# A change to a kernel

A Trainium2 kernel in raw Bass. Each change is traced through the code before it is run; then its result is given, and at the end why.

## The inputs

From the reference program:

~~~python
D_MODEL = 1024
BATCH = 1
SEQ = 512
DEPTH = 2
DEC_BATCH = 8
DEC_SEQ = 4
PAST_LEN = 4096
PAGE_SIZE = 128
ML_HEADS = 4
ML_DK = 64
ML_DV = 64
ML_W = ML_HEADS * ML_DV
GD_HEADS = 4
GD_DK = 128
GD_DV = 128
GD_KW = GD_HEADS * GD_DK
GD_VW = GD_HEADS * GD_DV
GD_CONV = 4
GD_CONV_CH = 2 * GD_KW + GD_VW
HG_HEADS = 4
HG_DK = 64
HG_DV = 64
HG_W = HG_HEADS * HG_DV
MIX_W = ML_W + GD_VW + HG_W
D_FF = -(-8 * D_MODEL // (3 * 256)) * 256
CHUNK = 64
EPS = 1e-6
NEG = -1e30
IN_SIZES = (ML_HEADS * ML_DK, ML_HEADS * ML_DK, ML_W, ML_W, ML_HEADS, ML_HEADS,
            GD_KW, GD_KW, GD_VW, GD_VW, GD_HEADS, GD_HEADS,
            HG_HEADS * HG_DK, HG_HEADS * HG_DK, HG_W, HG_W)
IN_WIDTH = sum(IN_SIZES)
kernel_name = 'hymba_style_mlstm_gdn_hgrn2_step'
_drawn_inputs = setup_inputs
def setup_inputs(seed: int = 0) -> dict:
    key = jax.random.key(seed)
    ks = jax.random.split(key, 24)
    f32 = jnp.float32
    def nrm(k, shape, scale):
        return jax.random.normal(k, shape, f32) * scale
    dt = jnp.exp(jax.random.uniform(ks[14], (DEPTH, GD_HEADS), f32, math.log(1e-3), math.log(0.1)))
    return {
        'x_prompt': nrm(ks[0], (BATCH, SEQ, D_MODEL), 1.0),
        'x_sample': nrm(ks[1], (DEC_BATCH, DEC_SEQ, D_MODEL), 1.0),
        'state_mlstm_C': nrm(ks[2], (DEPTH, DEC_BATCH, ML_HEADS, ML_DK, ML_DV), 0.1),
        'state_mlstm_n': jnp.abs(nrm(ks[3], (DEPTH, DEC_BATCH, ML_HEADS, ML_DK), 0.1)),
        'state_mlstm_m': nrm(ks[4], (DEPTH, DEC_BATCH, ML_HEADS), 0.5),
        'state_gdn_S': nrm(ks[5], (DEPTH, DEC_BATCH, GD_HEADS, GD_DK, GD_DV), 0.1),
        'state_gdn_conv': nrm(ks[6], (DEPTH, DEC_BATCH, GD_CONV - 1, GD_CONV_CH), 1.0),
        'state_hgrn_S': nrm(ks[7], (DEPTH, DEC_BATCH, HG_HEADS, HG_DK, HG_DV), 0.3),
        'norm1_w': 1.0 + nrm(ks[8], (DEPTH, D_MODEL), 0.02),
        'w_in': nrm(ks[9], (DEPTH, D_MODEL, IN_WIDTH), D_MODEL ** -0.5),
        'ml_i_bias': nrm(ks[10], (DEPTH, ML_HEADS), 0.1),
        'ml_f_bias': 3.0 + 3.0 * jax.random.uniform(ks[11], (DEPTH, ML_HEADS), f32),
        'ml_norm_w': 1.0 + nrm(ks[12], (DEPTH, ML_DV), 0.02),
        'gd_conv_w': nrm(ks[13], (DEPTH, GD_CONV, GD_CONV_CH), GD_CONV ** -0.5),
        'gd_A_log': jnp.log(jax.random.uniform(ks[15], (DEPTH, GD_HEADS), f32, 1.0, 16.0)),
        'gd_dt_bias': dt + jnp.log(-jnp.expm1(-dt)),
        'gd_norm_w': 1.0 + nrm(ks[16], (DEPTH, GD_DV), 0.02),
        'hg_lower_bounds': nrm(ks[17], (DEPTH, HG_HEADS * HG_DK), 0.1),
        'hg_norm_w': 1.0 + nrm(ks[18], (DEPTH, HG_DV), 0.02),
        'w_out': nrm(ks[19], (DEPTH, MIX_W, D_MODEL), MIX_W ** -0.5),
        'norm2_w': 1.0 + nrm(ks[20], (DEPTH, D_MODEL), 0.02),
        'w_gate_up': nrm(ks[21], (DEPTH, D_MODEL, 2 * D_FF), D_MODEL ** -0.5),
        'w_down': nrm(ks[22], (DEPTH, D_FF, D_MODEL), D_FF ** -0.5),
        'final_norm_w': 1.0 + nrm(ks[23], (D_MODEL,), 0.02),
    }
def setup_inputs(seed=0):
    import zlib
    import numpy as np
    out = dict(_drawn_inputs(seed))
    spreads = {}
    factors = {'ml_norm_w': 13.414,
     'gd_norm_w': 12.957,
     'hg_norm_w': 7.52,
     'norm2_w': 2.942,
     'final_norm_w': 8.462}
    for name, (base, spread) in spreads.items():
        noise = np.random.default_rng([zlib.crc32(name.encode()), seed]).standard_normal(out[name].shape)
        drawn = base * np.exp(spread * noise) if base else spread * noise
        out[name] = __import__('jax').numpy.asarray(drawn.astype(out[name].dtype))
    for name, factor in factors.items():
        out[name] = (out[name] * factor).astype(out[name].dtype)
    return out
~~~

## The kernel

This version passes the check below. Parts that the changes do not touch are left out, as marked.

~~~python
from contextlib import ExitStack, contextmanager
import numpy as np
import concourse.bass as bass
from concourse import mybir
F32 = mybir.dt.float32
F32R = mybir.dt.float32r
U32 = mybir.dt.uint32
ALU = mybir.AluOpType
ACT = mybir.ActivationFunctionType
AX = mybir.AxisListType
P = 128
D, SEQ, DEPTH, NSEQ, DSEQ = 1024, 512, 2, 8, 4
SAMP = NSEQ * DSEQ
TOK = SEQ + SAMP
HALF = TOK // 2
NT = SEQ // P + 1
H = 4
DKM, DKG, DKH = 64, 128, 64
CONV = 4
GT = 3 * H * DKG // P
KT = D // P
FF = 2816
FT = FF // P
MIX = H * (DKM + DKG + DKH)
EPS = 1e-6
# ... lines 26 to 28 left out
ML_QK, ML_VO, GD_QKV, GD_G, HG_QF, HG_IG = 0, 512, 1032, 2568, 3088, 3600
GROUP = 520
# ... lines 31 to 33 left out
LI, LF, GG, BETA = 0, 4, 8, 12
# ... lines 35 to 38 left out
def constants():
    s, t = np.meshgrid(np.arange(P), np.arange(P), indexing="ij")
    parts, at, n = [], {}, 0
    def put(name, a):
        nonlocal n
        at[name] = (n, a.shape[1])
# ... lines 45 to 71 left out
    sig = Signals(nc)
# ... lines 73 to 79 left out
def tile_rows(i):
    return SAMP if i == NT - 1 else P
class Memory:
    def __init__(self, nc, stack, const_at, n_const):
# ... lines 84 to 88 left out
        self.top = 0
        self.bank = [stack.enter_context(nc.psum_tensor(f"bank{i}", [P, 512], F32)) for i in range(8)]
# ... lines 91 to 93 left out
        self.hT_at = self.top
        self.hT = self.take(KT, TOK)
# ... lines 96 to 100 left out
        self.gdS = self.take(GT, NSEQ, CONV - 1 + DSEQ)
# ... lines 102 to 105 left out
        self.tokp = self.take(NT, 3, GROUP)
        self.act = self.view(work, FT, TOK)
        self.top, tokp_end = work + FT * TOK, self.top
        self.down_slab = self.take(SLOTS, 512)
        self.sq_sum, self.sq_spare = (self.view(self.top + i * TOK, TOK) for i in range(2))
        self.silu = self.take(4, HALF)
        self.rstd2 = self.take(TOK)
# ... lines 113 to 119 stand in the diff
        self.final_w = self.take(KT)
        self.mcol = self.take(4)
        self.mcol_s = self.take(4)
        self.S_gd = self.take(H, 1, DKG)
        self.m_ml = self.take(H, 1)
        assert self.top <= self.arena
# ... lines 126 to 131 left out
    def open_area(self):
        with self.tensor([ARENA], F32) as t:
            self.area = t
            at = self.words - 4 * (DKM + 1 + DKH)
# ... lines 136 to 147 left out
    def take(self, *shape):
        ap = self.view(self.top, *shape)
        self.top += int(np.prod(shape))
        assert self.top <= self.words
        return ap
    def c(self, name, rows=P):
        at, n = self.const_at[name]
        return self.const[0:rows, at:at + n]
def layer_rows(m):
# ... lines 157 to 166 stand in the diff
    with phase(nc) as (sig, block):
        @block.sync
        def _(sp):
            sp.dma_start(m.const, d["consts"]).then_inc(sig["const_loaded"], 16)
            for i in range(NT):
                src = d["x_prompt"][0, i * P:(i + 1) * P, :] if i < NT - 1 else \
                    d["x_sample"].rearrange("b t n -> (b t) n")
                sp.dma_start(xt[0:tile_rows(i), i, :], src).then_inc(sig[f"x{i}_loaded"], 16)
            sp.dma_start(lbr[0:2 * DEPTH, :],
# ... lines 176 to 181 stand in the diff
        @block.tensor
        def _(pe):
            pe.wait_ge(sig["const_loaded"], 16)
            pe.wait_ge(sig["bounds_loaded"], 16)
            pe.transpose(m.bank[0][:, 0:2 * DEPTH], lbr[0:2 * DEPTH, :], m.c("ident", 2 * DEPTH)[:, 0:2 * DEPTH]
                         ).then_inc(sig["bounds_turned"], 1)
            for i in range(NT):
                n = tile_rows(i)
                pe.wait_ge(sig[f"x{i}_loaded"], 16)
                for g in range(2):
# ... lines 192 to 194 left out
                    for k in range(4):
                        kt = 4 * g + k
                        mm = pe.transpose(m.bank[1 + u % 6][:, k * n:(k + 1) * n], xt[0:n, i, kt * P:(kt + 1) * P],
                                          m.c("ident", n)[:, 0:n])
# ... lines 199 to 204 stand in the diff
            dve.wait_ge(sig["bounds_turned"], 1)
            dve.tensor_copy(pr, b).then_inc(sig["bounds"], 1)
            dve.wait_ge(sig["bounds"], 1)
            dve.tensor_tensor(mx, pr[:, 0:2], pr[:, 2:4], ALU.max).then_inc(sig["bounds"], 1)
            dve.wait_ge(sig["bounds"], 2)
            for l in range(DEPTH):
# ... lines 211 to 225 left out
            for i in range(NT):
# ... lines 227 to 229 left out
                for step, left in enumerate((4, 2, 1)):
                    if step > 0:
                        dve.wait_ge(sig["halved"], 2 * i + step)
                    out = m.sq_sum[:, i * P:i * P + n].unsqueeze(1) if left == 1 else x[:, 0:left, 0:n]
                    dve.tensor_tensor(out, x[:, 0:left, 0:n], x[:, left:2 * left, 0:n], ALU.add
# ... lines 235 to 240 stand in the diff
            act.wait_ge(sig["bounds_shifted"], DEPTH)
            act.activation(pr, m.lb, ACT.Exp).then_inc(sig["bounds_exp"], 1)
            for i in range(NT):
                n = tile_rows(i)
# ... lines 245 to 254 left out
def three_passes(pe, out, wH, wL, hH, hL, first, last):
    pe.matmul(out, wH, hH, start=first, stop=False)
    pe.matmul(out, wH, hL, start=False, stop=False)
    return pe.matmul(out, wL, hH, start=False, stop=last)
def rows_of(w, one, k, cols):
    return w[one, k * P:(k + 1) * P, cols].rearrange("o p n -> (o p) n")
class Slabs:
    def __init__(self, sig, raw, high, low):
        self.sig, self.raw, self.highs, self.lows = sig, raw, high, low
        self.slots = raw.shape[1]
    def all_free(self, pe):
        for s in range(self.slots):
            pe.sem_inc(self.sig[f"slot{s}_used"], 1)
    def all_split(self, dve):
        for s in range(self.slots):
            dve.sem_inc(self.sig[f"slot{s}_split"], 1)
    def load(self, sp, s, n, src, width=512):
        sp.wait_ge(self.sig[f"slot{s}_split"], n + 1)
        dst = self.raw[:, s, 0:width]
        if len(src.shape) == 3:
            dst = dst.rearrange("p (g n) -> p g n", g=src.shape[1])
        sp.dma_start(dst, src).then_inc(self.sig[f"slot{s}_loaded"], 16)
    def high(self, act, s, n, width=512, freed=None):
        act.wait_ge(self.sig[f"slot{s}_loaded"], 16 * n + 16)
        act.wait_ge(*(freed or (self.sig[f"slot{s}_used"], n + 1)))
        act.copy(self.highs[:, s, 0:width], self.raw[:, s, 0:width]).then_inc(self.sig[f"slot{s}_high"], 1)
    def low(self, dve, s, n, width=512):
        dve.wait_ge(self.sig[f"slot{s}_high"], n + 1)
        dve.tensor_tensor(self.lows[:, s, 0:width], self.raw[:, s, 0:width],
                          self.highs[:, s, 0:width].bitcast(F32), ALU.subtract
                          ).then_inc(self.sig[f"slot{s}_split"], 1)
    def wait(self, pe, s, n):
        pe.wait_ge(self.sig[f"slot{s}_split"], n + 2)
    def used(self, s):
        return self.sig[f"slot{s}_used"]
HALF_OF = (slice(0, HALF), slice(HALF, TOK))
def norm_square(act, m, sig, k, sq):
    act.activation(sq, m.x[:, k], ACT.Square).then_inc(sig["squares"], 1)
def norm_sum(dve, m, sig, k, sq):
    if k < KT:
# ... lines 295 to 297 left out
        total, more = sq[k % 2], sq[k]
    else:
        dve.wait_ge(sig["square_sum"], KT - 2)
        total, more = sq[0], sq[1]
    dve.tensor_tensor(total, total, more, ALU.add).then_inc(sig["square_sum"], 1)
def norm_total(pe, m, sig, total):
    for half in range(2):
        pe.matmul(m.bank[half][:, 0:HALF], m.c("ones"), total[:, HALF_OF[half]], start=True, stop=True
                  ).then_inc(sig["total"], 1)
def norm_rstd(act, m, sig, rstd):
    for half in range(2):
        act.wait_ge(sig["total"], half + 1)
        act.activation(rstd[:, HALF_OF[half]], m.bank[half][:, 0:HALF], ACT.Ln, scale=1.0 / D, bias=EPS
                       ).then_inc(sig["rstd_ln"], 1)
    act.wait_ge(sig["rstd_ln"], 2)
    act.activation(rstd, rstd, ACT.Exp, scale=-0.5).then_inc(sig["rstd"], 1)
class Moving:
    def __init__(self, sig, made, high, low):
        self.sig, self.made, self.highs, self.lows = sig, made, high, low
    def high(self, act, k, wait=True):
        if wait:
            act.wait_ge(self.sig["h_made"], k + 1)
        act.copy(self.highs[:, k], self.made[:, k]).then_inc(self.sig["h_high"], 1)
    def low(self, dve, k, base=0):
        dve.wait_ge(self.sig["h_high"], base + k + 1)
        dve.tensor_tensor(self.lows[:, k], self.made[:, k], self.highs[:, k].bitcast(F32), ALU.subtract
                          ).then_inc(self.sig["h_split"], 1)
def norm_apply(dve, m, sig, h, w, rstd, behind, base=0):
    dve.wait_ge(sig["rstd"], 1)
    for k in range(KT + 1):
        if k < KT:
            dve.scalar_tensor_tensor(out=h.made[:, k], in0=m.x[:, k], scalar=w[:, k:k + 1], in1=rstd,
                                     op0=ALU.mult, op1=ALU.mult).then_inc(sig["h_made"], 1)
        if k > 0:
            h.low(dve, k - 1, base)
            behind(k - 1)
def feature_group(pe, m, sig, slabs, h, n, g, h_base=None, begin=0):
    for k in range(begin, KT):
        slabs.wait(pe, k, n)
        if h_base is not None:
            pe.wait_ge(sig["h_split"], h_base + k + 1)
        for b in range(8):
            t, half = b // 2, b % 2
            if k == 0:
                pe.wait_ge(sig["first_banks_read" if b < 4 else "last_banks_read"], 4 * g + b % 4 + 1)
            tile = slice(t * P, (t + 1) * P)
            mm = three_passes(pe, m.bank[b][:, 0:HALF], slabs.highs[:, k, tile], slabs.lows[:, k, tile],
                              h.highs[:, k, HALF_OF[half]], h.lows[:, k, HALF_OF[half]], k == 0, k == KT - 1)
            if k == KT - 1:
                mm.then_inc(sig["bank_done"], 1)
            elif b == 7:
# ... lines 349 to 373 stand in the diff
    END = NT - 1
    units, flat_units = [], [(n, p) for n in range(len(FLAT)) for p in range(NT)]
    while flat_units:
        at = len(units)
        units.append(("norm", at // 4 - 1) if at in (4, 8, 12, 16) else ("flat", flat_units.pop(0)))
    norm_sq = [m.view(bufs_at + i * SEQ, SEQ) for i in range(2)]
    low_part = m.view(bufs_at + 2 * SEQ, GROUP)
# ... lines 381 to 384 left out
    with parts, phase(nc) as (sig, block):
        def tensor(shape, dtype):
            return parts.enter_context(m.tensor(shape, dtype))
        slabs = Slabs(sig, tensor([KT, GROUP], F32), tensor([KT, GROUP], F32R), tensor([KT, GROUP], F32R))
        h = Moving(sig, made, tensor([KT, TOK], F32R), tensor([KT, TOK], F32R))
# ... lines 390 to 406 stand in the diff
            for key, name, n in (("ibias", "ml_i_bias", 4), ("fbias", "ml_f_bias", 4), ("negA", "gd_A_log", 4),
                                 ("dtb", "gd_dt_bias", 4), ("mlw", "ml_norm_w", 64), ("hgw", "hg_norm_w", 64),
                                 ("gdw", "gd_norm_w", 128)):
                sp.dma_start(rows[key], bc(d[name][one, :], P, n)).then_inc(sig["small_loaded"], 16)
            for n, c0 in enumerate((ML_QK, HG_QF) + tuple(c0 for _, c0, _ in FLAT)):
                for k in range(KT):
# ... lines 413 to 431 stand in the diff
                feature_group(pe, m, sig, slabs, h, g, g)
            for u, (kind, what) in enumerate(units, FIRST):
                pe.wait_ge(sig["first_banks_read" if u % 4 < 2 else "last_banks_read"],
                           2 * (u // 4 * 2 + u % 2) + 2)
                if kind == "norm":
                    for half in range(2):
                        pe.wait_ge(sig["norm_squares"], 2 * what + half + 1)
                        pe.matmul(m.bank[2 * (u % 4) + half][:, :], m.c("ones"), norm_sq[half], start=True, stop=True
                                  ).then_inc(sig["bank_done"], 1)
# ... lines 441 to 443 left out
                w2 = FLAT[n][2] // 2
                n_tok, tokens = tile_rows(i), slice(i * P, i * P + tile_rows(i))
                for k in range(KT):
                    if p == 0:
                        slabs.wait(pe, k, NF + n)
                    for half in range(2):
                        cols = slice(half * w2, (half + 1) * w2)
# ... lines 451 to 461 left out
                        if k == KT - 1:
                            mm.then_inc(sig["bank_done"], 1)
                        elif p == END and half == 1:
                            mm.then_inc(slabs.used(k), 1)
        def evacuate(eng, copy, mine):
# ... lines 467 to 478 stand in the diff
            def plain(g, to):
                features(g, lambda t: to[:, t, 0:SEQ], lambda t: to[:, t, SEQ:])
            def sample_unit(u, place, w2):
# ... lines 482 to 504 stand in the diff
                    return
                if (u % 4) // 2 != mine:
                    return
# ... lines 508 to 515 stand in the diff
            mine_behind = 1 - mine
            def step(g, evac):
                for k in range(6):
                    split(k, g + 1)
# ... lines 520 to 531 left out
            def deltanet():
# ... lines 533 to 535 left out
            def others():
# ... lines 537 to 539 left out
                for u, (kind, what) in enumerate(units, FIRST):
# ... lines 541 to 544 left out
                    place, _, width = FLAT[n]
# ... lines 546 to 556 left out
        def _(act):
            def convolve(t):
# ... lines 559 to 561 left out
            def norm(u, a):
# ... lines 563 to 570 left out
            def activations(n, p):
                if (n, p) == (0, 2):
                    act.wait_ge(sig["first_banks_read"], 4 + 4 * NF)
                    act.wait_ge(sig["last_banks_read"], 4 + 4 * NF)
                    act.activation(m.hgF[:, 0:2, :], m.hgF[:, 0:2, :], ACT.Silu)
                    act.activation(m.hgF[:, 2:4, :], m.hgF[:, 2:4, :], ACT.Sigmoid)
                elif p == 1 and n > 0:
                    act.wait_ge(sig["first_banks_read"], banks_read(False, last_unit(n - 1)))
                    act.wait_ge(sig["last_banks_read"], banks_read(True, last_unit(n - 1)))
                    if n == 1:
                        act.wait_ge(sig["sample_added"], 1)
# ... lines 582 to 586 left out
            def squares(a):
                if 2 * a >= 2 * H:
                    return
                for half in range(2):
                    if a > 0:
                        act.wait_ge(sig["normed"], 2 * a - 1 + half)
                    act.activation(norm_sq[half], m.gdF[:, 2 * a + half, CONV - 1:], ACT.Square
# ... lines 594 to 622 stand in the diff
                    dve.wait_ge(sig[f"conv{b}_stored"], t // 2)
                for tap in range(CONV):
                    src, w = m.gdF[:, t, tap:tap + SEQ], taps[:, tap, t:t + 1]
                    if tap == 0:
                        dve.tensor_scalar(acc[b], src, w, None, ALU.mult).then_inc(sig[f"conv{b}"], 1)
# ... lines 628 to 631 left out
            def norm(u, a):
                for half in range(2) if a >= 0 else ():
                    t = 2 * a + half
                    dve.wait_ge(sig["inverse_norm"], t + 1)
                    x = m.gdF[:, t, CONV - 1:]
                    dve.scalar_tensor_tensor(out=x, in0=x, scalar=DKG ** -0.5 if t < H else 1.0, in1=norm_sq[half],
# ... lines 638 to 669 stand in the diff
            pool.tensor_copy(last[:, :, 0:3], m.gdF[:, :, SEQ:SEQ + 3]).then_inc(sig["last_taken"], 1)
            for t in range(GT):
                cp = pool.tensor_copy(last[:, t, 3:27].rearrange("p (b j) -> p b j", b=NSEQ), m.gdS[:, t, :, DSEQ:])
            cp.then_inc(sig["last_taken"], 1)
            pool.wait_ge(sig["rows_placed"], 1)
            for j in range(CONV):
# ... lines 676 to 679 left out
                pool.tensor_tensor(dst, m.gdS[:, :, :, j:j + DSEQ], wj, ALU.mult).then_inc(sig["tap_scaled"], 1)
# ... lines 681 to 690 left out
def prep_phase(nc, m, d, l):
    one = bass.ds(l, 1)
    last = m.last
    m.top = m.arena + 6 * H * P
# ... lines 695 to 766 left out
    m.top = m.gdF_at
# ... lines 768 to 772 left out
def spread_tiles(m):
    n = 2 * SAMP + NSEQ * (2 * SAMP + DSEQ) - SAMP
    at = m.tokp_at
# ... lines 776 to 781 left out
def load_states(sp, m, d, l, st, sig):
    one = bass.ds(l, 1)
# ... lines 784 to 791 left out
        half, pair = slice(64 * (h % 2), 64 * (h % 2) + 64), h // 2
# ... lines 793 to 797 left out
def store_head(sp, d, l, st, who, h, sig):
    one = bass.ds(l, 1)
    odd = h % 2
    half, pair = slice(64 * odd, 64 * odd + 64), h // 2
# ... lines 802 to 818 left out
def chunk_phase(nc, m, st, nseq, c, d=None, l=None, prompt=None):
    sample = c is None
# ... lines 821 to 828 left out
    ident = m.c("ident", T)[:, 0:T]
    ones = m.c("ones")
    rows = layer_rows(m)
    def low(lv):
        return m.c(f"low{lv}", T)[:, 0:T]
# ... lines 834 to 841 left out
    m.top = m.arena
    padded = m.take(6, H, T)
    m.top = m.arena + 3 * H * P
# ... lines 845 to 853 left out
    at = m.top
    AM = [t4(), t4()]
    first = m.top
# ... lines 857 to 915 left out
    with phase(nc) as (sig, block):
# ... lines 917 to 927 left out
        def _(act):
            def rstd(ms, n, ready, name):
# ... lines 930 to 937 left out
            def norm(i):
# ... lines 939 to 1576 left out
CHUNKS = SEQ // P
def recurrence_phase(nc, m, d, l):
    T, W = P, H * P
    rows = layer_rows(m)
    ident, ones, upto, never = m.c("ident"), m.c("ones"), m.c("upto"), m.c("never")
# ... lines 1582 to 1600 left out
    def products(bank):
        x = bank.rearrange("p (h z t) -> p z h t", h=2, z=2)
        return x[:, 0], x[:, 1]
    def merged(ap):
        return ap.rearrange("p a b -> p (a b)")
    m.top = m.arena
# ... lines 1607 to 1627 left out
    cols = m.take(2, CHUNKS, 8)
# ... lines 1629 to 1633 left out
    S, C, Sh, mp = m.S_gd, m.C_ml, m.S_hg, m.m_ml
# ... lines 1635 to 1637 left out
    at = lambda c: slice(c * P, (c + 1) * P)
# ... lines 1639 to 1641 left out
    PER = {"p1": 6, "p1_taken": 6, "p2": 6, "turned": 5, "Y": 5, "X": 7, "An": 4, "kdec": 4, "bv": 4, "r": 4,
           "scores": LEVELS, "hacc": LEVELS + 1, "att": 2, "wexp": 4, "lk": LEVELS - 1, "lq": LEVELS, "bH": 2, "D": LEVELS, "lev": 2,
           "ekd": 2, "hqp": 2, "mqp": 2, "M": 4, "mW": 2, "den": 3, "h": 4, "S": 4, "C": 4, "Sh": 4,
           "ml_ms": 4, "gd_ms": 4, "hg_ms": 4, "mix": 12, "mix_turned": 2, "mix_taken": 2, "vext": 2}
    with phase(nc) as (sig, block):
# ... lines 1647 to 1890 left out
        def _(act):
# ... lines 1892 to 1970 left out
            def weighted_values(c):
# ... lines 1972 to 1974 left out
                for h in range(H):
                    act.activation(bv[c % 2][:, h], B2[:, h * DKG:(h + 1) * DKG], ACT.Copy,
                                   scale=m.gates[:, c, BETA + h:BETA + h + 1]).then_inc(sig["bv"], 1)
# ... lines 1978 to 2018 left out
            def outputs(c):
# ... lines 2020 to 2022 left out
                for h in range(H):
                    act.activation(mix[:, h * DKM:(h + 1) * DKM], mog[:, h * DKM:(h + 1) * DKM], ACT.Copy,
                                   scale=ms[:, h:h + 1]).then_inc(sig["mix"], 1)
# ... lines 2026 to 2131 left out
        def _(dve):
# ... lines 2133 to 2210 left out
            def hg_operands(c, lv):
# ... lines 2212 to 2221 left out
                by = bc(lev[:, 1, lv].rearrange("p (j k n) -> p j k n", j=2, n=n).unsqueeze(2), P, 2, 2, 64 // n, n)
# ... lines 2223 to 2305 left out
            def gd_gated(c):
# ... lines 2307 to 2309 left out
                first = H * DKM
                mul(mix[:, first:first + H * DKG], B4, tok(1, c, OG1, H * DKG)).then_inc(sig["gd_gated"], 1)
            def hg_gated(c):
# ... lines 2313 to 2315 left out
                first = H * (DKM + DKG)
# ... lines 2317 to 2330 left out
            dve.tensor_copy(cols, B7[:, 0:64].rearrange("p (a c n) -> p a c n", a=2, n=8)).then_inc(sig["cols"], 1)
# ... lines 2332 to 2413 left out
def output_phase(nc, m, d, l, st):
    one = bass.ds(l, 1)
# ... lines 2416 to 2418 left out
    silu, rstd = m.silu, m.rstd2
# ... lines 2420 to 2434 left out
    with parts, phase(nc) as (sig, block):
        def tensor(shape, dtype):
            return parts.enter_context(m.tensor(shape, dtype))
        slabs = Slabs(sig, m.down_slab, tensor([SLOTS, 512], F32R), tensor([SLOTS, 512], F32R))
        h = Moving(sig, m.hT, tensor([KT, TOK], F32R), tensor([KT, TOK], F32R))
        first = (tensor([TOK], F32R), tensor([TOK], F32R))
# ... lines 2441 to 2443 left out
        def _(sp):
            for k in range(KT):
                sp.dma_start(slabs.raw[:, k, :], rows_of(d["w_out"], one, k, slice(512, 1024))
                             ).then_inc(sig[f"slot{k}_loaded"], 16)
# ... lines 2448 to 2452 left out
            for k in range(KT):
                sp.sem_inc(sig[f"slot{k}_loaded"], 16)
# ... lines 2455 to 2459 left out
            store_head(sp, d, l, st, "s", 2, sig)
            load_group(2, range(4))
            store_head(sp, d, l, st, "s", 3, sig)
            store_maxima(sp, d, l, "s", m.mcol_s[DSEQ - 1:SAMP:DSEQ, :], sig)
# ... lines 2464 to 2474 stand in the diff
                    mm = pe.matmul(m.bank[b][:, 0:HALF], w[:, 0, b // 2 * P:(b // 2 + 1) * P], x[:, 0, HALF_OF[b % 2]],
                                   start=w is slabs.highs and x is h.highs, stop=False)
                return mm
            pe.wait_ge(sig["h_high"], 1)
            pe.wait_ge(sig["slot0_high"], 1)
            products(slabs.highs, h.highs)
            pe.wait_ge(sig["h_split"], 1)
            products(slabs.highs, h.lows)
            slabs.wait(pe, 0, 0)
            products(slabs.lows, h.highs).then_inc(slabs.used(0), 1)
        def first_gate_group(pe):
            EARLY, SPARE = 4, (6, 7)
            def part(k, banks):
                for b in banks:
                    t, half = b // 2, b % 2
                    if k == 0:
                        pe.wait_ge(sig["first_banks_read" if b < 4 else "last_banks_read"], 4 * OUT + b % 4 + 1)
                    tile = slice(t * P, (t + 1) * P)
                    mm = three_passes(pe, m.bank[b][:, 0:HALF], slabs.highs[:, k, tile], slabs.lows[:, k, tile],
                                      h.highs[:, k, HALF_OF[half]], h.lows[:, k, HALF_OF[half]], k == 0, k == KT - 1)
                    if k == KT - 1:
                        mm.then_inc(sig["bank_done"], 1)
                    elif b == 7:
                        mm.then_inc(slabs.used(k), 1)
# ... lines 2499 to 2515 left out
        def _(pe):
# ... lines 2517 to 2523 left out
            with pe.Fori(0, 2) as j:
                for k in range(FT):
# ... lines 2526 to 2528 left out
                    for b in range(8):
# ... lines 2530 to 2534 left out
                        high, low = (x[:, HALF_OF[half]] for x in act_parts(k))
# ... lines 2536 to 2544 left out
            pool.sem_inc(sig["first_banks_read"], 4)
            pool.sem_inc(sig["last_banks_read"], 4)
            pool.sem_inc(sig["products"], 4)
# ... lines 2548 to 2559 left out
        def _(act):
            def high(k, n):
                first = isinstance(n, int) and n == 0
                slabs.high(act, k, n, freed=(sig["bank_done"], 8 * n) if k == KT - 1 and not first else None)
# ... lines 2564 to 2618 left out
            def square(k):
                g, t = DOWN0 + k // 4, k % 4
                act.wait_ge(sig["first_banks_read" if t < 2 else "last_banks_read"], 4 * g + 4 + 2 * (t % 2) + 2)
# ... lines 2622 to 2628 left out
        def _(dve):
            def low(s, n):
                slabs.low(dve, s, n)
            def low_down(e):
                slabs.low(dve, *slot_fill(e))
            def tile(e):
                dve.wait_ge(sig["act_high"], e + 1)
                high, low = act_parts(e % FT)
                dve.tensor_tensor(low, m.act[:, e % FT], high.bitcast(F32), ALU.subtract
                                  ).then_inc(sig["act_split"], 1)
            def add(g, j):
                for b in range(8):
                    dve.wait_ge(sig["bank_done"], 8 * g + b + 1)
                    x = m.x[:, 4 * j + b // 2, HALF_OF[b % 2]]
# ... lines 2643 to 2649 stand in the diff
                    dve.wait_ge(sig["bank_done"], 8 * g + b + 1)
                    dve.wait_ge(sig["last_banks_read"], 4 * g + b + 1)
                    dve.wait_ge(sig["products"], 4 * (g - OUT) + b + 1)
                    dve.tensor_tensor(silu[:, b, :], m.bank[b][:, 0:HALF], rstd[:, HALF_OF[b % 2]], ALU.mult
                                      ).then_inc(sig["first_banks_read"], 1)
                for b in range(4):
                    dve.wait_ge(sig["bank_done"], 8 * g + 4 + b + 1)
                    out = m.act[:, bass.ds(2 * (g - OUT) + b // 2, 1), HALF_OF[b % 2]]
                    dve.tensor_tensor(out.rearrange("p o n -> p (o n)"), m.bank[4 + b][:, 0:HALF], rstd[:, HALF_OF[b % 2]],
                                      ALU.mult).then_inc(sig["last_banks_read"], 1)
            def product(g):
                for b in range(4):
                    dve.wait_ge(sig["gate_silu"], 4 * (g - OUT) + b + 1)
                    dve.wait_ge(sig["last_banks_read"], 4 * g + b + 5)
                    x = m.act[:, bass.ds(2 * (g - OUT) + b // 2, 1), HALF_OF[b % 2]].rearrange("p o n -> p (o n)")
                    dve.tensor_tensor(x, silu[:, b, :], x, ALU.mult).then_inc(sig["products"], 1)
            for k in range(KT):
                h.low(dve, k)
                dve.wait_ge(sig[f"slot{k}_high"], 1)
                dve.tensor_tensor(slabs.lows[:, k, :], ahead(m, k), slabs.highs[:, k, :].bitcast(F32), ALU.subtract
                                  ).then_inc(sig[f"slot{k}_split"], 1)
# ... lines 2671 to 2731 left out
def final_phase(nc, m, d):
    m.top = m.arena
    y = m.take(NT, D)
    rstd = m.take(NT)
    with phase(nc) as (sig, block):
# ... lines 2737 to 2763 left out
        def scale(i):
# ... lines 2765 to 2795 left out
def build(nc, d, const_at, n_const):
    with ExitStack() as stack:
# ... lines 2798 to 2801 left out
        for l in range(DEPTH):
            input_phase(nc, m, d, l)
            with m.open_area():
                prep_phase(nc, m, d, l)
                prompt = {"S_gd": m.S_gd, "C_ml": m.C_ml, "S_hg": m.S_hg, "m_ml": m.m_ml}
# ... lines 2807 to 2831 left out
    for name, shape in _OUTS:
# ... lines 2833 to 2836 left out
~~~

## The check

Each version is built for the chip and then run in the instruction-level simulator with its race detector on. The run must end, and the outputs must be finite and agree with the reference within bounds. A version can fail by a data race, a semaphore race, a deadlock, NaN or inf, wrong values, a read of memory that it has not written, or a refusal by the build. The simulator fills memory that was never written with NaN and refuses most reads of bytes that still belong to an earlier tile.

## Change 1, to the kernel above

~~~diff
--- before.py
+++ after.py
@@ -113,7 +113,7 @@
         assert self.top <= tokp_end
         self.top = tokp_end
         self.gates = self.take(NT, 16)
-        self.colw = self.take(64)
+        self.cols = self.take(DEPTH, 64)
         self.lb = self.take(DEPTH * 2)
         self.rows = self.take(16 + 64 + 64 + 128)
         self.lbl = self.take(2)
@@ -157,10 +157,25 @@
     r = m.rows
     return {"ibias": r[:, 0:4], "fbias": r[:, 4:8], "negA": r[:, 8:12], "dtb": r[:, 12:16],
             "mlw": r[:, 16:80], "hgw": r[:, 80:144], "gdw": r[:, 144:272]}
+AHEAD = 2
+OLD = NSEQ * (CONV - 1)
+def input_views(m):
+    keep, m.top = m.top, m.hT_at
+    acc = [m.take(SEQ) for _ in range(AHEAD)]
+    bufs_at = m.top
+    bufs = m.take(GT * P)
+    m.take(8)
+    rest, m.top = m.top, keep
+    return acc, bufs_at, bufs, rest
+def load_ahead(sp, m, d, l, sig):
+    acc, _, bufs, _ = input_views(m)
+    for k in range(AHEAD):
+        sp.dma_start(acc[k], d["w_in"][l, k * P:(k + 1) * P, GD_QKV:GD_QKV + 512]).then_inc(sig["ahead_loaded"], 16)
+    sp.dma_start(bufs[0:OLD, :], d["state_gdn_conv"][l].rearrange("b j n -> (b j) n")).then_inc(sig["ahead_loaded"], 16)
 def setup_phase(nc, m, d):
     m.top = m.arena
     xt = m.take(NT, D)
-    lbr, fwr = m.take(P), m.take(P)
+    lbr, fwr, lwr = m.take(P), m.take(P), m.take(P)
     pr = m.take(DEPTH * 2)
     mx, sm = m.take(2), m.take(2)
     sq = [m.take(KT, P) for _ in range(2)]
@@ -176,6 +191,15 @@
                          d["hg_lower_bounds"].rearrange("l (j p) -> (l j) p", p=P)).then_inc(sig["bounds_loaded"], 16)
             sp.dma_start(fwr[0:KT, :], d["final_norm_w"].rearrange("(k p) -> k p", p=P)
                          ).then_inc(sig["final_loaded"], 16)
+            for l in range(DEPTH):
+                at = 64 * l
+                sp.dma_start(lwr[at:at + 48, :], d["gd_conv_w"][l].rearrange("j (t p) -> (j t) p", p=P)
+                             ).then_inc(sig["layer_rows_loaded"], 16)
+                for first, name in ((48, "norm1_w"), (56, "norm2_w")):
+                    sp.dma_start(lwr[at + first:at + first + KT, :], d[name][l].rearrange("(k p) -> k p", p=P)
+                                 ).then_inc(sig["layer_rows_loaded"], 16)
+            load_ahead(sp, m, d, 0, sig)
+            sp.wait_ge(sig["ahead_loaded"], 16 * (AHEAD + 1))
         @block.gpsimd
         def _(pool):
             pool.memset(m.tokp[:, NT - 1], 0.0).then_inc(sig["last_tile_cleared"], 1)
@@ -199,6 +223,8 @@
                     mm.then_inc(sig["x_turned"], 1)
             pe.wait_ge(sig["final_loaded"], 16)
             pe.transpose(m.bank[7][:, 0:KT], fwr[0:KT, :], m.c("ident", KT)[:, 0:KT]).then_inc(sig["final_turned"], 1)
+            pe.wait_ge(sig["layer_rows_loaded"], 16 * 3 * DEPTH)
+            pe.transpose(m.bank[7][:, P:2 * P], lwr, m.c("ident")).then_inc(sig["layer_rows_turned"], 1)
         @block.vector
         def _(dve):
             b = m.bank[0][:, 0:2 * DEPTH]
@@ -235,6 +261,8 @@
                                       ).then_inc(sig["halved" if left > 1 else "summed"], 1)
             dve.wait_ge(sig["final_turned"], 1)
             dve.tensor_copy(m.final_w, m.bank[7][:, 0:KT])
+            dve.wait_ge(sig["layer_rows_turned"], 1)
+            dve.tensor_copy(m.cols.rearrange("p l n -> p (l n)"), m.bank[7][:, P:2 * P])
         @block.scalar
         def _(act):
             nc.scalar.preload_act_table_set(EXP_LN)
@@ -349,25 +377,21 @@
                 mm.then_inc(slabs.used(k), 1)
 def input_phase(nc, m, d, l):
     one = bass.ds(l, 1)
-    keep, m.top = m.top, m.hT_at
-    wrows = m.take(P)
-    acc = [m.take(SEQ) for _ in range(2)]
+    acc, bufs_at, bufs, rest = input_views(m)
+    keep, m.top = m.top, rest
     last = m.last = m.take(GT, 27)
-    bufs_at = m.top
-    bufs = m.take(GT * P)
-    m.take(8)
     sacc, stmp = m.take(GT, NSEQ, DSEQ), m.take(GT, NSEQ, DSEQ)
-    rstd = m.take(TOK)
+    rstd, rcol = m.take(TOK), m.take(8)
     assert m.top <= m.hT_at + KT * TOK
     m.top = keep
     made = m.view(m.tokp_at, KT, TOK)
     rows = layer_rows(m)
-    taps = m.colw[:, 0:48].rearrange("p (j t) -> p j t", j=CONV)
-    OLD = NSEQ * (CONV - 1)
+    taps = m.cols[:, l, 0:48].rearrange("p (j t) -> p j t", j=CONV)
+    norm_w = m.cols[:, l, 48:56]
     NF = 5
     FLAT = ((1, GD_G, 520), (0, ML_VO, 520), (2, HG_IG, 512))
     widths = [512] * NF + [w for _, _, w in FLAT]
-    PER = 5
+    PER = 4
     parts = ExitStack()
     FIRST = 4 * NF
     ORDER = (0, NT - 1, *range(1, NT - 1))
@@ -390,17 +414,12 @@
         both_parts = tensor([KT, 2 * SAMP], F32R)
         @block.sync
         def _(sp):
-            for at, name in ((48, "norm1_w"), (56, "norm2_w")):
-                sp.dma_start(wrows[at:at + KT, :], d[name][one].rearrange("o (k p) -> (o k) p", p=P)
-                             ).then_inc(sig["rows_loaded"], 16)
-            sp.dma_start(wrows[0:48, :], d["gd_conv_w"][one].rearrange("o j (t p) -> (o j t) p", p=P)
-                         ).then_inc(sig["rows_loaded"], 16)
             w = d["w_in"]
-            for k in range(KT):
-                slabs.load(sp, k, 0, rows_of(w, one, k, slice(GD_QKV, GD_QKV + 512)))
-                if k == 1:
-                    sp.dma_start(bufs[0:OLD, :], d["state_gdn_conv"][one].rearrange("o b j n -> (o b j) n")
-                                 ).then_inc(sig["stored_rows_loaded"], 16)
+            for k in range(AHEAD, KT):
+                sp.dma_start(slabs.raw[:, k, 0:512], rows_of(w, one, k, slice(GD_QKV, GD_QKV + 512))
+                             ).then_inc(sig[f"slot{k}_loaded"], 16)
+            for k in range(AHEAD):
+                sp.sem_inc(sig[f"slot{k}_loaded"], 16)
             with sp.Fori(1, 3) as j:
                 for k in range(KT):
                     slabs.load(sp, k, j, rows_of(w, one, k, bass.ds(j * 512 + GD_QKV, 512)))
@@ -413,19 +432,58 @@
                     width = widths[3 + n]
                     slabs.load(sp, k, 3 + n, rows_of(w, one, k, slice(c0, c0 + width)), width)
             sp.wait_ge(sig["small_loaded"], 7 * 16)
+        def first_group(pe):
+            EARLY, SPARE = 4, (6, 7)
+            def products(w, x):
+                for b in range(6):
+                    mm = pe.matmul(m.bank[b][:, 0:HALF], w[:, 0, b // 2 * P:(b // 2 + 1) * P], x[:, 0, HALF_OF[b % 2]],
+                                   start=w is slabs.highs and x is h.highs, stop=False)
+            def part(k, banks):
+                for b in banks:
+                    t, half = b // 2, b % 2
+                    tile = slice(t * P, (t + 1) * P)
+                    mm = three_passes(pe, m.bank[b][:, 0:HALF], slabs.highs[:, k, tile], slabs.lows[:, k, tile],
+                                      h.highs[:, k, HALF_OF[half]], h.lows[:, k, HALF_OF[half]], k == 0, k == KT - 1)
+                    if k == KT - 1:
+                        mm.then_inc(sig["bank_done"], 1)
+                    elif b == 7:
+                        mm.then_inc(slabs.used(k), 1)
+            def ready(k):
+                slabs.wait(pe, k, 0)
+                pe.wait_ge(sig["h_split"], k + 1)
+            pe.wait_ge(sig["h_high"], 1)
+            pe.wait_ge(sig["slot0_high"], 1)
+            products(slabs.highs, h.highs)
+            pe.wait_ge(sig["h_split"], 1)
+            products(slabs.highs, h.lows)
+            slabs.wait(pe, 0, 0)
+            products(slabs.lows, h.highs)
+            slabs.all_free(pe)
+            for k in range(1, EARLY):
+                ready(k)
+                part(k, range(6))
+            pe.wait_ge(sig["rows_placed"], 1)
+            for half in range(2):
+                pe.matmul(m.bank[SPARE[half]][:, 0:HALF], m.c("ones"), m.sq_sum[:, HALF_OF[half]], start=True, stop=True
+                          ).then_inc(sig["total"], 1)
+            for i in range(NT):
+                n = tile_rows(i)
+                mm = pe.matmul(m.bank[7][0:n, HALF + i:HALF + i + 1], m.sq_sum[:, i * P:i * P + n], m.c("ones")[:, 0:1],
+                               start=True, stop=True)
+            mm.then_inc(sig["total"], 1)
+            pe.wait_ge(sig["rstd_ln"], 4)
+            for k in range(EARLY):
+                part(k, SPARE)
+            for k in range(EARLY, KT):
+                ready(k)
+                part(k, range(8))
         @block.tensor
         def _(pe):
-            slabs.all_free(pe)
-            norm_total(pe, m, sig, m.sq_sum)
-            pe.wait_ge(sig["rows_loaded"], 48)
-            pe.transpose(m.bank[7][:, 0:64], wrows[0:64, :], m.c("ident", 64)[:, 0:64]).then_inc(sig["rows_turned"], 1)
-            pe.wait_ge(sig["stored_rows_loaded"], 16)
             for t in range(GT):
                 mm = pe.transpose(m.bank[6][:, t * OLD:(t + 1) * OLD], bufs[0:OLD, t * P:(t + 1) * P],
                                   m.c("ident", OLD)[:, 0:OLD])
             mm.then_inc(sig["stored_rows_turned"], 1)
-            pe.wait_ge(sig["rstd_ln"], 2)
-            feature_group(pe, m, sig, slabs, h, 0, 0, h_base=0)
+            first_group(pe)
             with pe.Fori(1, 3) as j:
                 feature_group(pe, m, sig, slabs, h, j, j)
             for g in range(3, NF):
@@ -467,12 +525,20 @@
             read = sig[("first_banks_read", "last_banks_read")[mine]]
             lows_taken = [0]
             def features(g, prompt, sample):
-                for t in (2 * mine, 2 * mine + 1):
+                def times_rstd(out, bank, cols):
+                    bank, by = (x.rearrange("p (b n) -> p b n", b=NSEQ) if len(out.shape) == 3 else x
+                                for x in (bank, rstd[:, cols]))
+                    return eng.tensor_tensor(out, bank, by, ALU.mult)
+                if mine == 0:
+                    return
+                eng.wait_ge(sig["rstd"], 1)
+                for t in range(4):
+                    taken = sig["first_banks_read" if t < 2 else "last_banks_read"]
                     eng.wait_ge(sig["bank_done"], 8 * g + 2 * t + 1)
-                    copy(prompt(t)[:, 0:HALF], m.bank[2 * t][:, 0:HALF]).then_inc(read, 1)
+                    times_rstd(prompt(t)[:, 0:HALF], m.bank[2 * t][:, 0:HALF], slice(0, HALF)).then_inc(taken, 1)
                     eng.wait_ge(sig["bank_done"], 8 * g + 2 * t + 2)
-                    copy(prompt(t)[:, HALF:SEQ], m.bank[2 * t + 1][:, 0:SEQ - HALF])
-                    copy(sample(t), m.bank[2 * t + 1][:, SEQ - HALF:HALF]).then_inc(read, 1)
+                    times_rstd(prompt(t)[:, HALF:SEQ], m.bank[2 * t + 1][:, 0:SEQ - HALF], slice(HALF, SEQ))
+                    times_rstd(sample(t), m.bank[2 * t + 1][:, SEQ - HALF:HALF], slice(SEQ, TOK)).then_inc(taken, 1)
             def conv(g):
                 features(g, lambda t: m.gdF[:, bass.ds(4 * g + t, 1), CONV - 1:].rearrange("p a n -> p (a n)"),
                          lambda t: m.gdS[:, bass.ds(4 * g + t, 1), :, CONV - 1:].rearrange("p a b n -> p (a b) n"))
@@ -482,23 +548,27 @@
                 ours = (u % 4) // 2 == mine
                 if not ours and mine == 0:
                     return
+                by = rcol[0:SAMP, NT - 1:NT]
                 for half in range(2) if ours else ():
                     bank = m.bank[2 * (u % 4) + half]
                     to = m.tokp[0:SAMP, NT - 1, place, half * w2:(half + 1) * w2]
                     eng.wait_ge(sig["bank_done"], 2 * u + half + 1)
                     if mine == 0:
-                        copy(to, bank[0:SAMP, 0:w2])
-                        copy(low_part[0:SAMP, half * w2:(half + 1) * w2], bank[SAMP:2 * SAMP, 0:w2]).then_inc(read, 1)
+                        copy(to, bank[0:SAMP, 0:w2], by)
+                        eng.copy(low_part[0:SAMP, half * w2:(half + 1) * w2], bank[SAMP:2 * SAMP, 0:w2]).then_inc(read, 1)
                     else:
                         sums = sig["sample_lows"]
-                        copy(to, bank[SAMP:2 * SAMP, 0:w2]).then_inc(sums, 1)
-                        lows_taken[0] += 1
+                        eng.tensor_copy(to, bank[SAMP:2 * SAMP, 0:w2]).then_inc(sums, 1)
+                        eng.wait_ge(sums, lows_taken[0] + 1)
+                        eng.tensor_tensor(to, to, bank[0:SAMP, 0:w2], ALU.add).then_inc(sums, 1)
+                        lows_taken[0] += 2
                         eng.wait_ge(sums, lows_taken[0])
-                        eng.tensor_tensor(to, to, bank[0:SAMP, 0:w2], ALU.add).then_inc(read, 1)
+                        copy(to, to, by).then_inc(read, 1)
                 if not ours:
                     to = m.tokp[0:SAMP, NT - 1, place, 0:2 * w2]
                     eng.wait_ge(sig["first_banks_read"], banks_read(False, u))
-                    eng.tensor_tensor(to, to, low_part[0:SAMP, 0:2 * w2], ALU.add).then_inc(sig["sample_added"], 1)
+                    eng.scalar_tensor_tensor(out=to, in0=low_part[0:SAMP, 0:2 * w2], scalar=by, in1=to,
+                                             op0=ALU.mult, op1=ALU.add).then_inc(sig["sample_added"], 1)
             def unit(u, i, place, w2):
                 if i == NT - 1:
                     sample_unit(u, place, w2)
@@ -508,8 +578,8 @@
                 n = tile_rows(i)
                 for half in range(2):
                     eng.wait_ge(sig["bank_done"], 2 * u + half + 1)
-                    copy(m.tokp[0:n, i, place, half * w2:(half + 1) * w2], m.bank[2 * (u % 4) + half][0:n, 0:w2]
-                         ).then_inc(read, 1)
+                    copy(m.tokp[0:n, i, place, half * w2:(half + 1) * w2], m.bank[2 * (u % 4) + half][0:n, 0:w2],
+                         rcol[0:n, i:i + 1]).then_inc(read, 1)
             return conv, plain, unit
         def stream(eng, split, copy, mine, convolve, norm, behind):
             conv, plain, unit = evacuate(eng, copy, mine)
@@ -594,29 +664,42 @@
                                    ).then_inc(sig["norm_squares"], 1)
             def high(k, n, freed=None, width=512):
                 slabs.high(act, k, n, width, freed)
-            act.sem_inc(sig["first_banks_read"], 4)
+            for k in range(KT):
+                if k < AHEAD:
+                    act.copy(slabs.highs[:, k, 0:512], acc[k]).then_inc(sig[f"slot{k}_high"], 1)
+                else:
+                    act.wait_ge(sig[f"slot{k}_loaded"], 16)
+                    act.copy(slabs.highs[:, k, 0:512], slabs.raw[:, k, 0:512]).then_inc(sig[f"slot{k}_high"], 1)
+                h.high(act, k)
             nc.scalar.preload_act_table_set(EXP_LN)
-            norm_rstd(act, m, sig, rstd)
-            slabs.high(act, 0, 0)
-            for k in range(KT):
-                h.high(act, k)
-                if k + 1 < KT:
-                    slabs.high(act, k + 1, 0)
-            deltanet, others = stream(act, high, act.copy, 0, convolve, norm, activations)
+            act.wait_ge(sig["total"], 3)
+            lasts = ((P, slice(0, NT - 1)), (SAMP, slice(NT - 1, NT)))
+            for half in range(2):
+                act.activation(rstd[:, HALF_OF[half]], m.bank[6 + half][:, 0:HALF], ACT.Ln, scale=1.0 / D, bias=EPS
+                               ).then_inc(sig["rstd_ln"], 1)
+            for n, cols in lasts:
+                act.activation(rcol[0:n, cols], m.bank[7][0:n, HALF + cols.start:HALF + cols.stop], ACT.Ln,
+                               scale=1.0 / D, bias=EPS).then_inc(sig["rstd_ln"], 1)
+            act.wait_ge(sig["rstd_ln"], 4)
+            act.activation(rstd, rstd, ACT.Exp, scale=-0.5).then_inc(sig["rstd"], 1)
+            for n, cols in lasts:
+                act.activation(rcol[0:n, cols], rcol[0:n, cols], ACT.Exp, scale=-0.5).then_inc(sig["rcol"], 1)
+            def scaled(out, bank, by):
+                return act.activation(out, bank, ACT.Copy, scale=by)
+            deltanet, others = stream(act, high, scaled, 0, convolve, norm, activations)
             deltanet()
             act.copy(both_parts[:, :, 0:SAMP], h.highs[:, :, SEQ:]).then_inc(sig["sample_parts"], 1)
             act.wait_ge(sig["h_split"], KT)
             act.copy(both_parts[:, :, SAMP:], h.lows[:, :, SEQ:]).then_inc(sig["sample_parts"], 1)
             act.wait_ge(sig["last_taken"], 2)
+            act.wait_ge(sig["rcol"], 2)
             others()
             act.wait_ge(sig["tap_added"], CONV - 1)
             act.activation(m.gdC.rearrange("p t n -> p (t n)"), sacc.rearrange("p t b n -> p (t b n)"), ACT.Silu)
         @block.vector
         def _(dve):
-            def copy(o, i):
-                if len(o.shape) == 3:
-                    i = i.rearrange("p (b n) -> p b n", b=NSEQ)
-                return dve.tensor_copy(o, i)
+            def scaled(out, bank, by):
+                return dve.tensor_scalar(out, bank, by, None, ALU.mult)
             def convolve(t):
                 b = t % 2
                 if t >= 2:
@@ -638,32 +721,36 @@
                                              op0=ALU.mult, op1=ALU.mult).then_inc(sig["normed"], 1)
             def low(k, n, freed=None, width=512):
                 slabs.low(dve, k, n, width)
-            slabs.all_split(dve)
-            dve.wait_ge(sig["rows_turned"], 1)
-            dve.tensor_copy(m.colw, m.bank[7][:, 0:64]).then_inc(sig["colw_ready"], 1)
-            def place_rows():
-                dve.wait_ge(sig["stored_rows_turned"], 1)
-                dve.tensor_copy(m.gdS[:, :, :, 0:CONV - 1],
-                                m.bank[6][:, 0:GT * OLD].rearrange("p (t b j) -> p t b j", t=GT, b=NSEQ)
-                                ).then_inc(sig["rows_placed"], 1)
-                dve.wait_ge(sig["rows_placed"], 1)
-                dve.sem_inc(sig["last_banks_read"], 4)
-            def behind(k):
-                if k == 0:
-                    slabs.low(dve, 0, 0)
-                    place_rows()
-                if k + 1 < KT:
-                    slabs.low(dve, k + 1, 0)
-            dve.wait_ge(sig["colw_ready"], 1)
-            norm_apply(dve, m, sig, h, m.colw[:, 48:56], rstd, behind)
-            deltanet, others = stream(dve, low, copy, 1, convolve, norm, lambda n, i: None)
+            def made(k):
+                dve.tensor_scalar(h.made[:, k], m.x[:, k], norm_w[:, k:k + 1], None, ALU.mult
+                                  ).then_inc(sig["h_made"], 1)
+            made(0)
+            made(1)
+            for k in range(KT):
+                h.low(dve, k)
+                dve.wait_ge(sig[f"slot{k}_high"], 1)
+                dve.tensor_tensor(slabs.lows[:, k, 0:512], acc[k] if k < AHEAD else slabs.raw[:, k, 0:512],
+                                  slabs.highs[:, k, 0:512].bitcast(F32), ALU.subtract
+                                  ).then_inc(sig[f"slot{k}_split"], 1)
+                if k + 2 < KT:
+                    made(k + 2)
+                if k == 1:
+                    dve.wait_ge(sig["stored_rows_turned"], 1)
+                    dve.tensor_copy(m.gdS[:, :, :, 0:CONV - 1],
+                                    m.bank[6][:, 0:GT * OLD].rearrange("p (t b j) -> p t b j", t=GT, b=NSEQ)
+                                    ).then_inc(sig["rows_placed"], 1)
+            deltanet, others = stream(dve, low, scaled, 1, convolve, norm, lambda n, i: None)
             deltanet()
             dve.wait_ge(sig["first_banks_read"], 16)
             dve.wait_ge(sig["last_banks_read"], 16)
             dve.wait_ge(sig["window_empty"], 1)
+            dve.wait_ge(sig["rcol"], 2)
             others()
         @block.gpsimd
         def _(pool):
+            slabs.all_split(pool)
+            pool.sem_inc(sig["first_banks_read"], 4)
+            pool.sem_inc(sig["last_banks_read"], 4)
             pool.memset(m.gdF[:, :, 0:CONV - 1], 0.0).then_inc(sig["window_empty"], 1)
             pool.wait_ge(sig["first_banks_read"], 16)
             pool.wait_ge(sig["last_banks_read"], 16)
@@ -2464,11 +2551,16 @@
             load_group(2, range(4, KT))
             with sp.Fori(3, UP) as j:
                 load_group(j, range(KT))
+            if l + 1 < DEPTH:
+                sp.wait_ge(sig["h_split"], 2 * KT)
+                load_ahead(sp, m, d, l + 1, sig)
             with sp.Fori(0, 2) as j:
                 for k in range(FT):
                     s, n = slot_fill(k)
                     slabs.load(sp, s, n + 2 * j, rows_of(d["w_down"], one, k, bass.ds(j * 512, 512)))
             sp.wait_ge(sig["state_stored"], STORES)
+            if l + 1 < DEPTH:
+                sp.wait_ge(sig["ahead_loaded"], 16 * (AHEAD + 1))
         def first_products(pe):
             def products(w, x):
                 for b in range(8):
@@ -2643,7 +2735,7 @@
                     dve.tensor_tensor(x, x, m.bank[b][:, 0:HALF], ALU.add
                                       ).then_inc(sig["first_banks_read" if b < 4 else "last_banks_read"], 1)
             def made(k):
-                dve.tensor_scalar(m.hT[:, k], m.x[:, k], m.colw[:, 56 + k:57 + k], None, ALU.mult
+                dve.tensor_scalar(m.hT[:, k], m.x[:, k], m.cols[:, l, 56 + k:57 + k], None, ALU.mult
                                   ).then_inc(sig["h_made"], 1)
             def scaled(g):
                 for b in range(4):
~~~

### Trace

1. Hunks in order.
- Memory: `colw` (64 words) becomes `cols` (DEPTH, 64).
- `input_views` carves `acc`, `bufs` out of the hT area; `load_ahead` sends 3 DMAs on `ahead_loaded`.
- Setup: `lwr`; 6 DMAs on `layer_rows_loaded`; a transpose into bank 7, columns 128 to 255; a DVE copy to `cols`.
- Input: `rcol`, `taps`, `norm_w`, PER 5 to 4; slots 0 and 1 read from `acc`; new `first_group` with banks 0-5 early, 6-7 later; `total` reaches 3, `rstd_ln` 4.
- Evacuation: DVE takes all four feature tiles and multiplies by `rstd`; flat units scale by `rcol`.
- Pool posts the initial `split`, `first_banks_read` and `last_banks_read` counts.
- Output: `load_ahead` behind `h_split` 16; `made` reads `m.cols[:, l, ...]`.

2. Space in the hT area: KT*TOK = 8*544 = 4352 words. `acc` 1024, `bufs` 1536, pad 8, `last` 324, `sacc` and `stmp` 384 each, `rstd` 544, `rcol` 8: 4212. The assert holds. `norm_sq` and `low_part` use 1024+520 = 1544 words from `bufs_at`, exactly `bufs` plus the pad.

3. Who writes `acc` and `bufs` before the first read? Layer 0: `load_ahead` in setup, then `wait_ge(sig["ahead_loaded"], 16 * (AHEAD + 1))`, which is 48 for three DMAs. Layer 1: the output phase waits for the same 48. The full count means that all data landed, as the Trainium skill's DMA page requires. Does the output load overwrite a live hT? `h_split` 16 follows each low part, and each low part follows its high part, so both reads of `made` are over. Whether left-out output lines use hT as scratch is not visible.

4. Slot counts. `all_split(pool)` gives 1 and the first low part gives 2; `slabs.wait(pe, k, 0)` needs 2, which takes both. `load` n=1 needs 2. `slot0_loaded` gets 16 from SP's `sem_inc`, then 32 from the next load; `high` n=1 waits for 32. `used`: `all_free` 1, then `part` at b=7 gives 2 for k=0..6, and `high` n=1 wants 2. Slot 7 gets no `used` increment at b=7; the visible `bank_done` branch matches `feature_group`. These agree.

5. `first_group`, k=0: banks 0-5 get high*high with start, then high*low and low*high. That is the same three passes. k=1..3 on banks 0-5, then `rows_placed`, which frees bank 6 after DVE's read. Totals go to banks 6 and 7, columns 0-271; column sums go to bank 7, columns 272-276. ACT waits for `total` 3 before any read, PE waits for `rstd_ln` 4 before `part(k, SPARE)`. So neither bank is touched by two engines at once. k=0 has start=True, and k=4..7 cover eight banks; `bank_done` reaches 8 in bank order.

6. Does it deadlock? DVE's `made(k + 2)` follows low part k; ACT's high part k needs `h_made` k+1. For k=0 and 1 these exist in advance; for k=7, `made(7)` comes at k=5. At k=1 DVE waits for `stored_rows_turned`, which PE posts first. ACT reaches `total` 3 after its eight high parts, none of which needs PE. It advances.

7. `acc` is reused by the convolution. ACT reads it for slot 0 and 1, DVE waits for `slot{k}_high` before its own read, and DVE later writes `acc[b]` behind its wait for group 0's `bank_done`, which PE posts after waiting for the splits of slots 0 and 1. The order exists.

8. Is `sq_sum` still intact, now that it is read after `made` is written into tokp? Its address rests on `SLOTS` and `work`, whose definitions are left out. This stays open.

9. Arithmetic: `h.made` now lacks rstd, which is a factor per token. Feature columns get `rstd[:, cols]`, token rows get `rcol`. For the sample, ACT writes high*by and DVE adds low*by; DVE's own half adds both and then scales. `lows_taken` goes up 2 with two increments. Shapes: columns 240-271 are 32, viewed as 8 by 4. Values agree.

10. `first_banks_read` now has Pool 4, DVE 20 and then ACT. PE for u=20 waits for 22, u=21 for 24. Could ACT's two from u=20 replace DVE's last two? If DVE's low part of slot 7 for fill 5 comes behind its evacuation of group 4, PE's u=20 is already ordered behind all 24. Those lines are left out. `activations` at (0, 2) also needs `last_banks_read` 24, all DVE, posted after its first-bank reads, so hgF is complete there.

11. Setup, bank 7. PE: `pe.transpose(m.bank[7][:, 0:KT], ...)` posts `final_turned`, then waits only for `layer_rows_loaded` 96 and runs `pe.transpose(m.bank[7][:, P:2 * P], lwr, ...)`. DVE: waits for `final_turned` 1, then `dve.tensor_copy(m.final_w, m.bank[7][:, 0:KT])`. Does anything hold the second transpose until that copy is over? PE waits for DMAs only. Does anything hold the copy until the transpose is over? `layer_rows_turned` is waited for after the copy. So the DVE read and the PE write of one bank, all four quadrants, are unordered. The columns are disjoint (0-7 against 128-255), but the Trainium skill's PSUM page says that disjoint columns of one bank and quadrant collide all the same, and that the guard goes by bank. In time, DVE is probably still summing the last tile when PE transposes, so a real overlap needs the small row loads to arrive late; no semaphore excludes it.

12. The remaining operands are legal: `lwr` is filled in all 128 rows (48+8+8 per layer, two layers), ACT's Copy takes a [P,1] scale, and DVE's instructions have at most one PSUM input. PER's use is left out.

13. Weighing: steps 3 to 7, 9 and 12 close on printed lines; 8 and 10 hang on unseen ones. Step 11 is the one printed fault, an unordered bank-7 pair in the first phase, hence met first. Its bytes do not overlap and its usual timing keeps the two apart. The forecast is a PSUM bank conflict in setup.

Verdict before the run: it fails with a data race (chance of passing: 50 in 100).

### Result

The version failed with a data race.

~~~text
PsumBankConflict: PSUM bank conflict (core 0): DVE READ(bank7) and the earlier PE WRITE(bank7) both use PSUM bank 7, partitions 0-31, and nothing orders them: the earlier instruction is PE instruction #43 and engine DVE is only synchronized with PE instructions through #42.
Prior Instruction I-130 :  PE Matmult wait:S[layer_rows_loaded]>=96 out=[dt.float32@bank7_set+128:[[512, 128], [1, 128]]] in=[dt.float32@sbuf_set:[[31444, 128], [1, 128]], dt.float32@arena1_set+5376:[[21756, 128], [1, 128]]] start_tensor_calc=True stop_tensor_calc=True is_transpose=True tile_size=(128, 128) tile_position=(0, 0)  update:S[layer_rows_turned]++1
Current Instruction I-184 : DVE TensorCopy wait:S[final_turned]>=1 out=[dt.float32@sbuf_set+30346:[[31444, 128], [1, 8]]] in=[dt.float32@bank7_set:[[512, 128], [1, 8]]] 
~~~

## Trying a fix

Step 11 found this fault: DVE's READ of bank 7 is the copy to `m.final_w` behind `final_turned` 1, known only through PE #42. PE #43 is the `lwr` transpose, waiting for `layer_rows_loaded` 96. Waiting for `layer_rows_turned` before both copies supplies the order.

~~~diff
--- before.py
+++ after.py
@@ -261,6 +261,6 @@
                                       ).then_inc(sig["halved" if left > 1 else "summed"], 1)
             dve.wait_ge(sig["final_turned"], 1)
+            dve.wait_ge(sig["layer_rows_turned"], 1)
             dve.tensor_copy(m.final_w, m.bank[7][:, 0:KT])
-            dve.wait_ge(sig["layer_rows_turned"], 1)
             dve.tensor_copy(m.cols.rearrange("p l n -> p (l n)"), m.bank[7][:, P:2 * P])
         @block.scalar
~~~

Both PE writes of bank 7 now precede both DVE reads, and PE's second transpose waits only for DMAs, so no cycle arises. No count or space changes. The hidden risk lies in the input phase: Pool's initial four `first_banks_read` and `last_banks_read` increments come after `all_split`, so DVE's increments are not visibly ordered behind them. The address of `sq_sum` also rests on left-out lines. A pass is somewhat likelier than not. Chance of passing: 60 in 100.

The patched version passed the check.

The run confirms that ordering bank 7's accesses removes the conflict; nothing was run on a chip. The patch cures the fault and gives up the copy to `m.final_w` overlapping the layer-row loads and their transpose. PE could instead wait for a signal from that copy before the second transpose. The forecast's two worries, the order of Pool's increments and the place of `sq_sum`, brought no report; the second was marked as resting on left-out lines.

## Why change 1 failed

The deciding rule, from the message and the Trainium skill's PSUM page: two engines on one bank and quadrant must be ordered, even at disjoint columns. Before the change, the final transpose was setup's one bank-7 write among the printed lines, and the copy waited for it. On a chip an overlap gives `PSUM_COLLISION` and mostly wrong read data; a chip is exposed whenever timing makes the two meet (not run).

The trace in hindsight. Step 11 decided it. Two phrases in steps 6 and 10 are false. In step 6, "none of which needs PE": ACT's high parts of `h` from k=4 on need `made(4)` and later, which follow DVE's wait for `stored_rows_turned`; PE posts that before any wait of its own in the phase, so the conclusion survives. In step 10, "it also needs `last_banks_read` 24, all DVE": of those 24, Pool posts 4 and DVE 20. Its conclusion survives, since the twenty are the five groups' evacuations.

Steps 8 and 10 rested on left-out lines, and said so. The patched version passes with the same `sq_sum` reads and bank counts, which answers both doubts for the simulator, not for a chip. Step 3's doubt about hT as scratch in the output phase is answered likewise; step 13 was wrong to count steps 3 and 12 as closed on printed lines, since step 12 left PER's use open.

To carry over. When a change adds a second TensorE write to a PSUM bank that another engine already reads, and the two share a 32-partition quadrant, check that that read and the new write are ordered by semaphores, even at disjoint columns: a wait on the first write alone does not order them.
